# A change to a kernel

A Trainium2 kernel in raw Bass. Each change is traced through the code before it is run; then its result is given, and at the end why.

## The inputs

From the reference program:

~~~python
D_MODEL = 1024
BATCH = 1
SEQ = 1024
DEPTH = 1
GRID_W = 64
N_MIXERS = 3
HEAD_DIM = 64
D_FF = 4 * D_MODEL
D_PLE = 256
NA_HEADS = D_MODEL // HEAD_DIM
NA_KH_MAX = 8
NA_KW = 16
GQA_HEADS = D_MODEL // HEAD_DIM
GQA_KV_HEADS = GQA_HEADS // 4
GQA_GROUP = GQA_HEADS // GQA_KV_HEADS
Q_BLOCK = 128
ROPE_THETA = 10000.0
ML_HEADS = 8
ML_DV = D_MODEL // ML_HEADS
ML_DQK = ML_DV // 2
ML_CHUNK = 64
N_A = (DEPTH + N_MIXERS - 1) // N_MIXERS
N_B = (DEPTH + N_MIXERS - 2) // N_MIXERS
N_C = DEPTH // N_MIXERS
DN_ALPHA = (2 * DEPTH) ** 0.25
DN_BETA = (8 * DEPTH) ** -0.25
EPS = 1e-6
kernel_name = 'hybrid_natten_gqa_mlstm_encoder'
~~~

The reference program's inputs, by name, type and shape:

~~~text
x: float32 [1, 1024, 1024]
p: float32 [1, 1, 1024, 256]
na_w_qkv: float32 [1, 1024, 3072]
na_rpb: float32 [1, 16, 15, 31]
na_w_o: float32 [1, 1024, 1024]
gq_w_qkv: float32 [0, 1024, 1536]
gq_q_norm: float32 [0, 64]
gq_k_norm: float32 [0, 64]
gq_w_o: float32 [0, 1024, 1024]
ml_w_in: float32 [0, 1024, 3104]
ml_b_gates: float32 [0, 32]
ml_norm_g: float32 [0, 1024]
ml_w_o: float32 [0, 1024, 1024]
ln1_g: float32 [1, 1024]
ln1_b: float32 [1, 1024]
w_ff1: float32 [1, 1024, 4096]
w_ff2: float32 [1, 4096, 1024]
ln2_g: float32 [1, 1024]
ln2_b: float32 [1, 1024]
w_ple_gate: float32 [1, 1024, 1024]
w_ple_proj: float32 [1, 256, 1024]
~~~

## The kernel

This version passes the check below. Parts that the changes do not touch are left out, as marked.

~~~python
from contextlib import ExitStack
import numpy as np
import concourse.bass as bass
from concourse import mybir
P = 128
D = 1024
T = 1024
HEAD = 64
HEADS = D // HEAD
PAIRS = HEADS // 2
GRID_W = 64
ROWS = T // GRID_W
KH, KW = 8, 16
GC = 8
GROUPS = T // P
KC = D // P
HALF = 512
# ... lines 18 to 20 left out
PLE = 256
PC = PLE // P
# ... lines 23 to 29 left out
K_, Q_ = range(2)
W_COLUMN = {K_: D, Q_: 0}
# ... lines 32 to 66 stand in the diff
    return [d for d in (-1, 0, 1) if 0 <= g + d < GROUPS]
def runs_of(g):
# ... lines 69 to 75 left out
def pairs_at(g):
    at = [(g // UNITS - 1, g % UNITS + UNITS), (g // UNITS, g % UNITS)]
    return [(j, s) for j, s in at if 0 <= j < PAIRS]
def pv_units_at(s):
    out = []
    for h in range(2):
        for k in range(GROUPS):
# ... lines 83 to 95 stand in the diff
class Shared:
    pass
def aligned(at):
    return (at + 31) // 32 * 32
def build_program(nc, x, p, w_qkv, rpb, w_o, ln1_g, ln1_b, w_ff1, w_ff2, ln2_g, ln2_b, w_gate, w_proj, mask, out):
    with ExitStack() as ctx:
        S = Shared()
        S.raw_at = aligned(nc.sbuf_base)
        S.raw = ctx.enter_context(nc.sbuf_tensor("weight_raw", [P, 4, D], F32))
        S.ident = ctx.enter_context(nc.sbuf_tensor("identity", [P, P], F32))
        S.act_at = aligned(nc.sbuf_base)
        S.act = [ctx.enter_context(nc.sbuf_tensor(f"act_T_{n}", [P, KC, T], F32R)) for n in ("hi", "lo")]
        S.free_at = aligned(nc.sbuf_base)
        KB = 1024
        S.x1_tile = nc.alloc_sbuf_tensor_at("x1_tile", [P, 2, D], F32, offset=S.free_at + 96 * KB)
        S.gate_w = [[nc.alloc_sbuf_tensor_at(f"gate_w_{n}{i}", [P, D], F32R, offset=S.free_at + place * KB)
                     for i, place in enumerate(places)]
                    for n, places in (("hi", (80, 88, 64, 68)), ("lo", (84, 92, 76, 72)))]
        S.ps = [ctx.enter_context(nc.psum_tensor(f"bank{i}", [P, HALF], F32)) for i in range(8)]
        S.oT = nc.dram_tensor("attention_T", [PAIRS, P, T], F32).ap()
        S.v_parts = nc.dram_tensor("v_parts", [PAIRS, P, GROUPS, 2, 2, HEAD], F32)
        S.rpb_rows = nc.dram_tensor("rpb_rows", [GC, HEADS, DR, 3 * GC], F32).ap()
        S.rpb_stored = ctx.enter_context(nc.semaphore("rpb_rows_stored"))
        S.raw_in, S.wo_in, S.ff_in = ([ctx.enter_context(nc.semaphore(f"{n}_raw_in{i}")) for i in range(4)]
                                      for n in ("qkv", "w_o", "mlp"))
        S.x1 = nc.dram_tensor("x_after_attention", [GROUPS, P, D], F32).ap()
        S.x1T = nc.dram_tensor("x1_transposed", [2, 2, P, KC // 2, HALF], F32).ap()
        S.gated = nc.dram_tensor("gate", [GROUPS, P, D], F32).ap()
        S.embedded = nc.dram_tensor("ple_embedding", [GROUPS, P, D], F32).ap()
        S.y0 = nc.dram_tensor("residual_and_ple", [GROUPS, P, D], F32).ap()
        S.hid = nc.dram_tensor("hidden_combinations", [len(PRODUCTS), UNITS1, P, HALF], F32).ap()
        S.out_stored = ctx.enter_context(nc.semaphore("out_stored"))
        S.embed_stored = [ctx.enter_context(nc.semaphore(f"embed_stored{i}")) for i in range(3)]
        S.wo_hi, S.wo_lo = (ctx.enter_context(nc.semaphore(f"w_o_{n}_done")) for n in ("hi", "lo"))
        S.x1_stored = [ctx.enter_context(nc.semaphore(f"x1_stored{i}")) for i in range(2)]
        S.x11 = nc.alloc_sbuf_tensor_at("x1_T_B11", [P, KC // 2, HALF], F32, offset=S.free_at + 56 * KB)[:, :, :]
        S.whole = [nc.alloc_sbuf_tensor_at(f"x1_T_whole{q}", [P, KC // 2, P], F32, offset=at)[:, :, :]
                   for q, at in enumerate((S.free_at + 120 * KB, S.free_at + 124 * KB - 128))]
        S.x1T_stored = ctx.enter_context(nc.semaphore("x1_T_stored"))
        S.y_full, S.y_free, S.x1_ready, S.x1_turned, S.x1_copied, S.x1_lo, S.gate_hi, S.gate_lo = (
            ctx.enter_context(nc.semaphore(n)) for n in ("y_full", "y_free", "x1_ready", "x1_turned", "x1_T_copied",
                                                         "x1_T_lo_done", "gate_w_hi_done", "gate_w_lo_done"))
        S.block = ctx.enter_context(nc.Block())
# ... lines 139 to 149 left out
LAST = PAIRS - 1
LN_STEPS = 6
BLOCK_CHUNKS = 4
def load_rows(sp, S, slot, a, row, rows=1, cols=D, column=0):
    width = a.shape[-1]
    src = bass.AP(a.tensor, a.offset + row * width + column, [[width, P], [P * width, rows], [1, cols]])
    return sp.dma_start(S.raw[:, slot, :].rearrange("p (k n) -> p k n", k=rows), src)
# ... lines 157 to 218 left out
def layer_norm_finish(nc, dve, row, mv, gain, shift, chain, at, deviation, count, ready):
# ... lines 220 to 225 left out
    for h in range(2):
        cols = slice(h * HALF, (h + 1) * HALF)
# ... lines 228 to 230 left out
def attention(nc, S, x, w_qkv, rpb, mask, w_o, p, w_proj, ln_g, ln_b, w_gate):
    with ExitStack() as ctx:
        def sb(name, shape, dt=F32):
            return ctx.enter_context(nc.sbuf_tensor(name, shape, dt))
        def sem(name):
            return ctx.enter_context(nc.semaphore(name))
# ... lines 237 to 262 left out
        proj_full = sem("proj_full")
        proj_free = sem("proj_free")
# ... lines 265 to 268 left out
        score_full = sem("score_full")
        score_done = sem("score_done")
# ... lines 271 to 279 left out
        turned_lo = sem("tile_lo_done")
        pv_done = sem("pv_done")
        low_done = sem("out_low_done")
        out_done = sem("out_done")
# ... lines 284 to 286 left out
        proj_w_lo = sem("w_proj_lo_done")
        p_turned = sem("p_turned")
        p_hi = sem("p_hi_done")
        p_lo = sem("p_lo_done")
        embed_full = sem("embed_full")
        embed_out = sem("embed_out")
# ... lines 293 to 296 left out
        wo_hi, wo_lo = S.wo_hi, S.wo_lo
# ... lines 298 to 300 left out
        o_lo = sem("attention_lo_done")
        y_full, y_free = S.y_full, S.y_free
# ... lines 303 to 324 left out
        def at(name, shape, offset, dt=F32):
# ... lines 326 to 336 left out
        def wo(part, n):
            return S.w[part][:, n, :, :].rearrange("p k n -> p (k n)") if n < 2 else wo_late[n - 2][:, part, :]
# ... lines 339 to 342 left out
            return S.act[part][:, :, HALF + (t + 1) * P:HALF + (t + 2) * P]
        TILES = [(t, t % 2, t // 2) for t in range(GROUPS)]
# ... lines 345 to 351 stand in the diff
            return KC + W_LOWS * (2 * jn + kind) + pieces
        def high_count(kind, jn, pieces=W_HIGHS):
            return KC + W_HIGHS * (2 * jn + kind) + pieces
# ... lines 355 to 364 left out
        def x_chunk(k, t):
            first, tiles = (0, GROUPS) if t is None else (t * (GROUPS // 2), GROUPS // 2)
# ... lines 367 to 373 left out
        proj_ps, score_ps, tile_ps, out_ps = S.ps[0:2], S.ps[2:4], S.ps[4:6], S.ps[6:8]
        Q_SCALE = HEAD ** -0.5
# ... lines 376 to 383 left out
        def p_turns_at(s):
            return [n for n, at_step in enumerate(P_TURN_STEP) if at_step == s]
# ... lines 386 to 390 left out
        def _(sp):
# ... lines 392 to 394 left out
            def load_bias(h, jn):
                for qr in range(ROWS):
                    r0 = min(max(qr - KH // 2, 0), ROWS - KH)
                    start = (2 * jn + h) * DR * 3 * GC + (r0 - qr + KH - 1) * 3 * GC
                    if qr == 0:
                        sp.wait_ge(bias_ready, 2 * jn + h + 1 if jn else 2)
# ... lines 401 to 403 left out
            def k_twice(par, jn):
                for h in range(2):
# ... lines 406 to 412 stand in the diff
                return sp.dma_start(v_raw(k), bass.AP(w_qkv.tensor, w_qkv.offset + V_COLUMN + k * P * 3 * D + c * HALF,
                                                      [[3 * D, P], [1, HALF]]))
            def store_v(n):
                c, g = divmod(n, GROUPS)
                row = 2 * 2 * HEAD
                sp.wait_ge(v_lo, n + 1)
                dst = bass.AP(S.v_parts, (c * (PAIRS // 2) * P * GROUPS + g) * row,
# ... lines 420 to 422 left out
            def load_v(par, jn):
                row = GROUPS * 2 * 2 * HEAD
                sp.dma_start(v_cat[:, par, :, :, :, :].bitcast(F32).rearrange("p g h a d -> p (g h a d)"),
                             bass.AP(S.v_parts, jn * P * row, [[row, P], [1, row]])).then_inc(v_in[par], 16)
# ... lines 427 to 477 left out
            def store_out(j):
                sp.wait_ge(out_done, 4 * j + (4 + 2))
                sp.dma_start(bass.AP(S.oT.tensor, j * P * T, [[T, P], [1, T]]), o_st[:, :]).then_inc(out_stored, 16)
            for j in range(LAST):
                if j + 2 < PAIRS:
                    next_w(K_, j + 2)
                if j == LAST - 1:
                    load_p(1)
                    for k in range(PC):
                        if k:
                            sp.wait_ge(w_lo, low_count(K_, LAST))
                        load_rows(sp, S, k, w_proj, k * P).then_inc(ple_in[k], 16)
# ... lines 490 to 492 left out
                sp.wait_ge(pv_done, UNITS * j + 3)
                load_v(1 - j % 2, j + 1)
                if j + 2 < PAIRS:
                    next_w(Q_, j + 2)
                if j == LAST - 1:
                    sp.wait_ge(w_lo, low_count(Q_, LAST))
                    load_p(0)
# ... lines 500 to 512 stand in the diff
                    place, a = ((gain, ln_g), (shift, ln_b))[LN_LOAD_STEP.index(u)]
                    sp.wait_ge(proj_full, PAIR_GROUPS * PAIRS)
                    src = bass.AP(a.tensor, a.offset, [[0, P], [P, KC], [1, P]])
                    sp.dma_start(place, src).then_inc(ln_in, 16)
                if u in EARLY_LOAD_STEP:
                    i = EARLY_LOAD_STEP.index(u)
                    sp.wait_ge(out_stored, 16 * PAIRS)
                    sp.dma_start(early_raw(i)[:, 0:LAST, :], bass.AP(S.oT.tensor, i * P, [[T, P], [P * T, LAST], [1, P]]))\
                      .then_inc(early_in[i], 16)
# ... lines 522 to 528 stand in the diff
            for i in range(2):
                sp.dma_start(o_raw[:, i, 0:LAST, :],
                             bass.AP(S.oT.tensor, (2 + i) * P, [[T, P], [P * T, LAST], [1, P]])).then_inc(o_in[i], 16)
            sp.wait_ge(out_done, 4 * LAST + (4 + 2))
            for i in range(2):
                sp.dma_start(o_raw[:, i, LAST, :], o_st[:, (2 + i) * P:(3 + i) * P]).then_inc(o_in[i], 16)
            store_out(LAST)
# ... lines 536 to 539 left out
            def load_x(t, par):
                sp.wait_ge(y_free, 2 * t + 2)
# ... lines 542 to 578 left out
        def _(pool):
# ... lines 580 to 584 left out
            def split(kind, jn, i):
                part = slice(i * KC // W_LOWS, (i + 1) * KC // W_LOWS)
                pool.wait_ge(w_hi, high_count(kind, jn, i * W_HIGHS // W_LOWS + 1))
                nc.gpsimd.tensor_tensor(
                    w[1][:, kind, part, :], S.raw[:, kind + 1, :].rearrange("p (k n) -> p k n", k=KC)[:, part, :],
                    w[0][:, kind, part, :].bitcast(F32), ALU.subtract).then_inc(w_lo, 1)
            def normalise(j, u):
                n = P * len(blocks_of(u % GROUPS))
                pool.wait_ge(recip_done, UNITS * j + (u + 1))
                nc.gpsimd.tensor_tensor(prob[:, u % 4, 0:n], prob[:, u % 4, 0:n],
                                        recip[:, u % 4:u % 4 + 1].to_broadcast([P, n]), ALU.mult).then_inc(prob_ready, 1)
# ... lines 596 to 610 left out
            for kind in (K_, Q_):
                for i in range(W_LOWS):
                    split(kind, 0, i)
            pool.wait_ge(mask_loaded, 16)
# ... lines 615 to 631 stand in the diff
                        continue
                    if s == MASK_STEP[h]:
                        pool.wait_ge(score_done, UNITS * (jn - 1) + (GROUPS * (h + 1) + 2))
# ... lines 635 to 640 stand in the diff
                    nc.gpsimd.tensor_tensor(o_part[1][:, par, :, :], o_raw[:, par, :, :],
                                            o_part[0][:, par, :, :].bitcast(F32), ALU.subtract).then_inc(o_lo, 1)
                if t - 2 in GATE_SPLIT_TILE:
                    gate_low(nc, pool, nc.gpsimd, S, GATE_SPLIT_TILE.index(t - 2))
            for each in TILES:
                tile(*each)
        @block.scalar
        def _(act):
# ... lines 649 to 659 stand in the diff
                                     ACT.Copy, scale=Q_SCALE if kind == Q_ else 1.0).then_inc(proj_hi, 1)
            def first_split(k):
                act.wait_ge(*(chunk_there(k) if k else (w_first_in, 16)))
                nc.scalar.activation(w_v[0][0][:, k, :], v_raw(k), ACT.Copy).then_inc(first_hi, 1)
            def second_split(k):
                act.wait_ge(*second_w_there(k))
                nc.scalar.activation(w_v[0][1][:, k, :], v_raw(k), ACT.Copy).then_inc(w_hi, 1)
            def v_high(n):
# ... lines 668 to 670 left out
                nc.scalar.activation(v_place[n % V_PLACES][:, :, 0, :], v_bank(n).rearrange("p (e d) -> p e d", d=HEAD),
                                     ACT.Copy).then_inc(v_hi, 1)
# ... lines 673 to 675 left out
            def turned_tile(j, u):
                g = u % GROUPS
                act.wait_ge(turned, UNITS * j + (u + 1))
                act.wait_ge(pv_done, UNITS * j + (u + 1))
                for first, count in runs_of(g):
                    at = first - blocks_of(g)[0]
                    last = nc.scalar.activation(pT_part(pT[0], g, first, count),
                                                tile_ps[u % 2][:, at * P:(at + count) * P].rearrange(
                                                    "p (b q) -> p b q", b=count), ACT.Copy)
                last.then_inc(turned_hi, 1)
            def softmax_exp(j, u):
                g = u % GROUPS
                n = P * len(blocks_of(g))
                act.wait_ge(score_done, UNITS * j + (u + 1 + 2))
# ... lines 690 to 692 left out
            def out_low(j, h, b):
                act.wait_ge(pv_done, UNITS * j + (GROUPS * h + (5 if b == 0 else 8) + 3))
                act.wait_ge(out_done, 4 * j + (2 * h + b + 1))
                nc.scalar.activation(o_low[0:HEAD, b, :], out_ps[b][HEAD:P, :], ACT.Copy).then_inc(low_done, 1)
            def proj_work(s):
                if s in PROJ_STEP:
                    k = PROJ_STEP.index(s)
                    act.wait_ge(proj_full, PAIR_GROUPS * PAIRS - 1)
# ... lines 701 to 707 stand in the diff
                act.wait_ge(embed_full, u + 1)
                if u == 2:
                    act.wait_ge(bias_ready, 2 * PAIRS + 2)
                if u >= 3:
# ... lines 712 to 729 stand in the diff
                    nc.scalar.activation(early_part(0, t)[:, 0:LAST, :], early_raw(t)[:, 0:LAST, :], ACT.Copy)\
                        .then_inc(early_hi, 1)
                if s == LAST_SPLIT_STEP:
                    act.wait_ge(out_done, 4 * LAST + (3 + 2))
                    for t in range(2):
                        nc.scalar.activation(early_part(0, t)[:, LAST, :], o_st[:, t * P:(t + 1) * P], ACT.Copy)\
# ... lines 736 to 746 left out
            for n in range(V_TILES):
# ... lines 748 to 751 left out
                if n == GROUPS:
# ... lines 753 to 764 stand in the diff
                j, s = divmod(g, UNITS)
# ... lines 766 to 789 stand in the diff
                act.wait_ge(y_full, 2 * t + 2)
                nc.scalar.activation(o_part[0][:, par, :, :], o_raw[:, par, :, :], ACT.Copy).then_inc(o_hi, 1)
            def tile(t, par, nth):
                if t < GROUPS - 2:
                    split(t + 2, par, nth + 1)
                if t in GATE_SPLIT_TILE:
                    i = GATE_SPLIT_TILE.index(t)
# ... lines 797 to 808 left out
            for each in TILES:
# ... lines 810 to 817 stand in the diff
                if kind == Q_:
                    low = nc.vector.scalar_tensor_tensor(out=q_st[other, par, h, cols], in0=src, scalar=Q_SCALE,
                                                         in1=q_st[own, par, h, cols].bitcast(F32), op0=ALU.mult,
                                                         op1=ALU.subtract)
# ... lines 822 to 829 stand in the diff
                                        ALU.subtract).then_inc(first_lo, 1)
# ... lines 831 to 845 left out
            def turned_tile(j, u):
                dve.wait_ge(turned_hi, UNITS * j + (u + 1))
                g = u % GROUPS
                for first, count in runs_of(g):
                    at = first - blocks_of(g)[0]
                    last = nc.vector.tensor_tensor(
                        pT_part(pT[1], g, first, count),
                        tile_ps[u % 2][:, at * P:(at + count) * P].rearrange("p (b q) -> p b q", b=count),
                        pT_part(pT[0], g, first, count).bitcast(F32), ALU.subtract)
                last.then_inc(turned_lo, 1)
            def add_bias(j, u):
# ... lines 857 to 864 left out
                dve.wait_ge(score_full, UNITS * j + (u + 1))
                dve.wait_ge(exp_done, UNITS * j + (u + 1))
                nc.vector.memset(spare[:, u % 2:u % 2 + 1], 0.0)
                nc.vector.tensor_tensor_reduce(out=score[:, u % 2, 0:n], in0=score_ps[u % 2][:, 0:n], in1=table,
                                               scale=-1.0, scalar=3e38, op0=ALU.add, op1=ALU.min,
                                               accum_out=nmax[:, u % 4:u % 4 + 1]).then_inc(score_done, 1)
            def invert_total(j, u):
                dve.wait_ge(exp_done, UNITS * j + (u + 1 + 2))
                nc.vector.reciprocal(recip[:, u % 4:u % 4 + 1], total[:, u % 4:u % 4 + 1]).then_inc(recip_done, 1)
            def out_sum(j, h, b):
                if h == 0 and b == 0:
                    dve.wait_ge(out_stored, 16 * j + 16)
                dve.wait_ge(low_done, 4 * j + (2 * h + b + 1))
# ... lines 878 to 884 stand in the diff
            for k in range(2):
# ... lines 886 to 888 left out
            for k in range(2, KC):
                first_split(k)
                x_low(k, 0)
# ... lines 892 to 900 stand in the diff
                                        early_part(0, t)[:, 0:LAST, :].bitcast(F32), ALU.subtract).then_inc(early_lo, 1)
            def wo_low(n):
                dve.wait_ge(wo_hi, n + 1)
                nc.vector.tensor_tensor(wo(1, n), S.raw[:, n % 4, :], wo(0, n).bitcast(F32), ALU.subtract).then_inc(wo_lo, 1)
            def proj_low(k):
                dve.wait_ge(proj_w_hi, k + 1)
                nc.vector.tensor_tensor(S.act[1][:, 2 * k:2 * k + 2, 0:HALF], S.raw[:, k, :].rearrange("p (h n) -> p h n", h=2),
                                        S.act[0][:, 2 * k:2 * k + 2, 0:HALF].bitcast(F32), ALU.subtract).then_inc(proj_w_lo, 1)
            def p_low(n):
                dve.wait_ge(p_hi, n + 1)
                nc.vector.tensor_tensor(pT_place(1, n), p_bank(n)[:, :], pT_place(0, n).bitcast(F32),
                                        ALU.subtract).then_inc(p_lo, 1)
            def last_low():
                for t in range(2):
                    dve.wait_ge(o_hi, t + 1)
                    nc.vector.tensor_tensor(early_part(1, t)[:, LAST, :], o_st[:, t * P:(t + 1) * P],
                                            early_part(0, t)[:, LAST, :].bitcast(F32), ALU.subtract).then_inc(o_lo, 1)
# ... lines 918 to 946 stand in the diff
                dve.wait_ge(tile_x_in[par], 16 * nth + 16)
                dve.wait_ge(x1_stored[par], 16 * nth + 16)
                for h in range(2):
                    cols = slice(h * HALF, (h + 1) * HALF)
                    dve.wait_ge(y_full, 2 * t + (h + 1 + 4))
                    nc.vector.scalar_tensor_tensor(out=row[:, cols], in0=xin[:, par, cols], scalar=ALPHA,
                                                   in1=S.ps[2 * par + h][:, :], op0=ALU.mult, op1=ALU.add)\
                        .then_inc(y_free, 1)
                    dve.wait_ge(y_free, 2 * t + (h + 1 + 4))
# ... lines 956 to 961 left out
            for each in TILES:
# ... lines 963 to 975 stand in the diff
                                          S.act[ap][:, k, t * HALF:(t + 1) * HALF],
                                          start=(i == 0), stop=(i == GROUP_MMS - 1))
                    if i == GROUP_MMS - 1:
                        mm.then_inc(proj_full, 1)
# ... lines 980 to 1021 left out
            def turn_p(j, u):
                pe.wait_ge(prob_ready, UNITS * j + (u + 1))
                pe.wait_ge(turned_lo, UNITS * j + (u + 1))
# ... lines 1025 to 1028 left out
            def scores(par, j, u):
                h, g = u // GROUPS, u % GROUPS
# ... lines 1031 to 1040 stand in the diff
                                          k_st[part][:, par, h, cols], start=(part == 0), stop=(part == 1))
                mm.then_inc(score_full, 1)
            def weigh_v(par, j, nth, h, k):
                u = GROUPS * h + min(k + 1, GROUPS - 1)
                pe.wait_ge(turned_lo, UNITS * j + (u + 1 + 2))
                if k == 0:
                    if h == 0:
                        pe.wait_ge(v_in[par], 16 * nth + 16)
                    pe.wait_ge(out_done, 4 * j + (2 * h + 1))
                if k == 3:
                    pe.wait_ge(out_done, 4 * j + (2 * h + 2))
# ... lines 1052 to 1063 left out
                            stop=(part == 1 and k == (4 if b == 0 else 7)), skip_group_check=True)
                mm.then_inc(pv_done, 1)
# ... lines 1066 to 1075 stand in the diff
                mm.then_inc(p_turned, 1)
            def embed(u):
# ... lines 1078 to 1085 stand in the diff
                    for n, (wp, ap) in enumerate(PASSES):
                        mm = nc.tensor.matmul(embed_bank(u)[:, :],
                                              pT_place(ap, 2 * (t // 4) + k)[:, (t % 4) * P:(t % 4 + 1) * P],
                                              proj_part(wp, k, half), start=(k == 0 and n == 0), stop=(k == PC - 1 and n == 2))
                mm.then_inc(embed_full, 1)
# ... lines 1091 to 1123 left out
            for k in range(1, KC - TAIL):
                for n in range(FIRST_TILES):
# ... lines 1126 to 1128 left out
                    if n == 4 and k == KC - TAIL - 1:
                        for half in range(2):
                            turn_x(k + 2, half)
                    first_products(n, k)
            for n in range(FIRST_TILES):
                for k in range(KC - TAIL, KC):
                    first_products(n, k)
# ... lines 1136 to 1159 stand in the diff
            early_products(1, 0, 6)
            early_products(0, 2 * LAST, 2 * KC)
            early_products(1, 6, 2 * KC)
            def tile(t, par, nth):
                if t >= 2:
                    pe.wait_ge(o_lo, t + (1 + 2))
                    for h in range(2):
                        pe.wait_ge(y_free, 2 * t + (h + 1))
# ... lines 1168 to 1179 left out
UNIT = 2 * P
# ... lines 1181 to 1206 left out
def mlp(nc, S, w_ff1, w_ff2, ln_g, ln_b, w_gate, out):
    with ExitStack() as ctx:
        def at(name, shape, offset, dt=F32):
            return nc.alloc_sbuf_tensor_at(name, shape, dt, offset=offset)
        def sem(name):
            return ctx.enter_context(nc.semaphore(name))
# ... lines 1213 to 1331 left out
        def piece(n):
            block, t = (A11, A12, A22, A21)[n // PAIR_TILES], n % PAIR_TILES
            return t + PAIR_TILES * (block in (A12, A22)), int(block in (A21, A22))
        def w1_raw(u, q):
            half = S.raw[:, 2 * (u % 2):2 * (u % 2) + 2, :].rearrange("p a (k n) -> p (a k) n", n=UNIT)
# ... lines 1337 to 1399 left out
        def _(sp):
            def load_w1(u):
# ... lines 1402 to 1405 left out
                half = S.raw[:, 2 * (u % 2):2 * (u % 2) + 2, :].rearrange("p a (k n) -> p (a k) n", n=UNIT)
# ... lines 1407 to 1411 left out
            def store_sigmoid(n):
                t, half = piece(n)
                sp.wait_ge(sigmoid, n + 1)
                sp.dma_start(S.gated[t][:, half * HALF:(half + 1) * HALF], gated[n % 4]).then_inc(sig_stored, 16)
            def load_piece(n):
                t, half = piece(n)
                cols = slice(half * HALF, (half + 1) * HALF)
# ... lines 1419 to 1426 left out
            def store_piece(n):
                t, half = piece(n)
# ... lines 1429 to 1470 left out
            def load_y(q):
                first = PAIR_TILES * (q in (A21, A22))
                src = bass.AP(S.y0.tensor, first * P * D + HALF * (q in (A12, A22)), [[D, P], [P * D, PAIR_TILES], [1, HALF]])
                cols = slice(HALF * (q in (A12, A22)), HALF * (q in (A12, A22)) + HALF)
# ... lines 1475 to 1553 left out
        def _(act):
# ... lines 1555 to 1570 left out
            def x_high(i, t):
                cols = slice(t * P, (t + 1) * P)
# ... lines 1573 to 1742 left out
            def normalise(t):
                act.wait_ge(affine, 2 * t + 2)
                nc.scalar.activation(y[:, t, :], y[:, t, :], ACT.Identity, bias=mv[:, t, 5:6],
                                     scale=mv[:, t, 4:5]).then_inc(normalised, 1)
# ... lines 1747 to 1785 left out
        def _(dve):
            nc.vector.memset(eps[:, :], EPS)
            def x_low(i, t):
                cols = slice(t * P, (t + 1) * P)
# ... lines 1790 to 1805 left out
            def last_low(b):
                dve.wait_ge(last_hi, LAST_PARTS.index(b) + 1)
                nc.vector.tensor_tensor(last_part(1, b), b_sum[:, b, :, :], last_part(0, b).bitcast(F32),
                                        ALU.subtract).then_inc(last_lo, 1)
# ... lines 1810 to 1830 left out
            def x_sum(i, t):
                cols = slice(t * P, (t + 1) * P)
# ... lines 1833 to 2329 left out
~~~

## The check

Each version is built for the chip and then run in the instruction-level simulator with its race detector on. The run must end, and the outputs must be finite and agree with the reference within bounds. A version can fail by a data race, a semaphore race, a deadlock, NaN or inf, wrong values, a read of memory that it has not written, or a refusal by the build. The simulator fills memory that was never written with NaN and refuses most reads of bytes that still belong to an earlier tile.

## Change 1, to the kernel above

~~~diff
--- before.py
+++ after.py
@@ -32,35 +32,35 @@
 V_COLUMN = 2 * D
 PASSES = ((0, 0), (0, 1), (1, 0))
 UNITS = 2 * GROUPS
-NORMAL, TURN, PARTS, WEIGH = 2, 3, 4, 5
+TURN, LOW, WEIGH = 2, 3, 4
 STEPS = PAIRS * UNITS + WEIGH + 1
 GROUP_MMS = KC * len(PASSES)
 PAIR_GROUPS = 4
 FILL = PAIR_GROUPS * GROUP_MMS
 STEP_FILL = FILL // UNITS
-HALF_FILL = GROUP_MMS // STEP_FILL
-EVAC_STEP = [(HALF_FILL * (gi + 1), HALF_FILL * (gi + 1) + 1) for gi in range(PAIR_GROUPS)]
+LAG = 2
+AHEAD = FILL - LAG * STEP_FILL
 V_HALVES = 2
 V_TILES = V_HALVES * GROUPS
 FIRST_TILES = 6
 V_PLACES = 4
 W_HIGHS, W_LOWS = 2, 4
-Q_HIGH_STEP = (2, 6)
-K_HIGH_STEP = (10, 14)
-Q_LOW_STEP = (3, 4, 7, 8)
-K_LOW_STEP = (11, 12, 15, 16)
-MASK_STEP, COPY_STEP = (9, 1), (13, 5)
+HIGH_STEP = {K_: (13, 16), Q_: (5 + UNITS, 8 + UNITS)}
+LOW_STEP = {K_: (14, 15, 17, 18), Q_: (6 + UNITS, 7 + UNITS, 9 + UNITS, 10 + UNITS)}
+MASK_STEP, COPY_STEP = (11, 3), (12, 4)
 PROJ_STEP, PROJ_LOW_STEP = (0, 1), (1, 2)
-P_TURN_STEP = (1, 2, 3, 4)
-EMBED_AT = {5: 1, 6: 1, 7: 1, 8: 2, 9: 1, 10: 2, 11: 1, 12: 2, 13: 1, 14: 2, 15: 2}
-WO_SPLIT_STEP = (5, 6, 7, 9, 11, 12, 16, 17)
-WO_LOAD_STEP = {4: 4, 5: 5, 7: 6, 8: 7}
+P_TURN_STEP = (0, 2, 6, 7)
+EMBED_AT = {4: 1, 5: 2, 6: 1, 8: 2, 9: 2, 10: 1, 11: 2, 12: 1, 13: 2, 14: 1, 15: 1}
+WO_HIGH_STEP = (4, 6, 8, 10, 12, 14, 16, 17)
+WO_LOW_STEP = (6, 8, 10, 12, 14, 16, 17, 18)
+WO_LOAD_STEP = {2: 4, 4: 5, 8: 6, 10: 7}
+OUT_STORE_STEP, THIRD_WO_STEP = 3, 4
 EARLY_SPLIT_STEP, EARLY_LOW_STEP = (13, 14), (14, 16)
-EARLY_LOAD_STEP = (2, 3)
+EARLY_LOAD_STEP = (6, 7)
 LN_LOAD_STEP = (11, 13)
 EARLY_PRODUCTS = {16: 2, 17: 3, 18: 3, 19: 3, 20: 3}
 EARLY_ORDER = [(0, 0), (1, 0), (0, 1), (1, 1)] + [(k, h) for k in range(2, KC) for h in range(2)]
-LAST_SPLIT_STEP = 20
+LAST_SPLIT_STEP = 19
 GATE_LOAD_TILE = (1, 1, 4, 5)
 GATE_SPLIT_TILE = (2, 3, 5)
 def blocks_of(g):
@@ -83,13 +83,18 @@
             if s == GROUPS * h + min(k + 1, GROUPS - 1) + WEIGH:
                 out.append((h, k))
     return out
-def out_evac_at(j, s):
-    steps = {(h, b): GROUPS * h + WEIGH + (10 if b else 6) for h in range(2) for b in range(2)}
+def out_low_at(j, s):
+    steps = {(h, b): GROUPS * h + WEIGH + (8 if b else 5) for h in range(2) for b in range(2)}
     if j == PAIRS - 1:
-        steps[1, 1] = GROUPS + WEIGH + 8
+        steps[1, 1] = GROUPS + WEIGH + 7
     return [at for at in steps if steps[at] == s]
-def evacs_at(s):
-    return [(gi, h) for gi in range(PAIR_GROUPS) for h in range(2) if EVAC_STEP[gi][h] == s]
+def evacs_at(g):
+    at = [((jn, gi, h), UNITS * (jn - 1) + GROUP_MMS // STEP_FILL * (gi + 1) + LAG + h)
+          for jn in range(PAIRS) for gi in range(PAIR_GROUPS) for h in range(2)]
+    return [which for which, step in at if step == g]
+def pieces_at(steps, g):
+    return [(kind, jn, i) for jn in range(1, PAIRS) for kind in steps for i, step in enumerate(steps[kind])
+            if UNITS * (jn - 2) + step == g]
 def embeds_at(s):
     first = sum(EMBED_AT[i] for i in EMBED_AT if i < s)
     return range(first, first + EMBED_AT.get(s, 0))
@@ -345,7 +350,7 @@
         def proj_part(part, k, half):
             return S.act[part][:, 2 * k + half, 0:HALF]
         def p_bank(n):
-            return proj_ps[n % 2]
+            return proj_ps[n == 3]
         WARM = (4, 4)
         TAIL = 2
         def low_count(kind, jn, pieces=W_LOWS):
@@ -406,7 +411,7 @@
                     own, other = slice(HEAD * h, HEAD * (h + 1)), slice(HEAD * (1 - h), HEAD * (2 - h))
                     for part in range(2):
                         if h == 0 and part == 0:
-                            sp.wait_ge(proj_free, PAIR_GROUPS * jn + (2 + 2))
+                            sp.wait_ge(proj_free, 2 * PAIR_GROUPS * jn + (4 + 4))
                         sp.dma_start(k_st[part][other, par, h, :].bitcast(F32),
                                      k_st[part][own, par, h, :].bitcast(F32)).then_inc(k_doubled, 16)
             def load_w_v(k, c):
@@ -500,13 +505,13 @@
                 k_twice(1 - j % 2, j + 1)
                 if j + 2 < PAIRS:
                     load_bias(0, j + 2)
-            for n in range(4):
-                if n < PC:
-                    sp.wait_ge(proj_w_lo, n + 1)
-                else:
-                    sp.wait_ge(p_turned, 2 * (n - 1))
-                load_rows(sp, S, n, w_o, n * P).then_inc(S.wo_in[n], 16)
-            store_out(LAST - 1)
+            def load_wo(n):
+                load_rows(sp, S, n % 4, w_o, n * P).then_inc(S.wo_in[n % 4], 16)
+            for n in range(PC):
+                sp.wait_ge(proj_w_lo, n + 1)
+                load_wo(n)
+            sp.wait_ge(p_turned, 2)
+            load_wo(2)
             for u in range(2 * GROUPS):
                 t, half = divmod(u, 2)
                 if u in LN_LOAD_STEP:
@@ -522,7 +527,12 @@
                 if u in WO_LOAD_STEP:
                     n = WO_LOAD_STEP[u]
                     sp.wait_ge(wo_lo, n - 3)
-                    load_rows(sp, S, n % 4, w_o, n * P).then_inc(S.wo_in[n % 4], 16)
+                    load_wo(n)
+                if u == OUT_STORE_STEP:
+                    store_out(LAST - 1)
+                if u == THIRD_WO_STEP:
+                    sp.wait_ge(p_turned, 4)
+                    load_wo(3)
                 sp.wait_ge(embed_out, u + 1)
                 sp.dma_start(S.embedded[t, :, half * HALF:(half + 1) * HALF], embed_place(u)).then_inc(embed_stored[u % 3], 16)
             sp.wait_ge(score_full, UNITS * PAIRS)
@@ -615,17 +625,31 @@
             for h in range(2):
                 mask_bias(h, 16 * ROWS)
                 copy_bias(h)
-            for i in range(W_LOWS):
-                split(K_, 1, i)
-            for g in range(PAIRS * UNITS + NORMAL):
-                if g >= NORMAL:
-                    normalise(*divmod(g - NORMAL, UNITS))
+            for g in range(-UNITS, 0):
+                for piece in pieces_at(LOW_STEP, g):
+                    split(*piece)
+            def wo_high(n, half):
+                cols = slice(half * HALF, (half + 1) * HALF)
+                if half == 0:
+                    if n == 0:
+                        pool.wait_ge(proj_full, PAIR_GROUPS * PAIRS)
+                    elif n == 2:
+                        pool.wait_ge(score_full, UNITS * LAST)
+                    elif n == 5:
+                        pool.wait_ge(pv_done, UNITS * LAST + 3)
+                    elif n == 6:
+                        pool.wait_ge(score_full, UNITS * PAIRS)
+                    pool.wait_ge(S.wo_in[n % 4], 16 * (n // 4 + 1))
+                copied = nc.gpsimd.tensor_copy(wo(0, n)[:, cols], S.raw[:, n % 4, cols])
+                if half:
+                    copied.then_inc(wo_hi, 1)
+            for g in range(STEPS):
                 j, s = divmod(g, UNITS)
-                for jo, so in pairs_at(g):
-                    if jo + 1 < PAIRS and so in Q_LOW_STEP:
-                        split(Q_, jo + 1, Q_LOW_STEP.index(so))
-                    if jo + 2 < PAIRS and so in K_LOW_STEP:
-                        split(K_, jo + 2, K_LOW_STEP.index(so))
+                last = g - UNITS * LAST
+                if g < PAIRS * UNITS:
+                    normalise(j, s)
+                for piece in pieces_at(LOW_STEP, g):
+                    split(*piece)
                 for h in range(2):
                     jn = j + 1 - h
                     if not 0 < jn < PAIRS:
@@ -635,6 +659,9 @@
                         mask_bias(h, 16 * ROWS * (jn + 1))
                     if s == COPY_STEP[h]:
                         copy_bias(h)
+                for half in range(2):
+                    if last - half in WO_HIGH_STEP:
+                        wo_high(WO_HIGH_STEP.index(last - half), half)
             def tile(t, par, nth):
                 if t >= 2:
                     pool.wait_ge(o_hi, t + 1)
@@ -649,11 +676,13 @@
             def split(kind, jn, i):
                 part = slice(i * KC // W_HIGHS, (i + 1) * KC // W_HIGHS)
                 act.wait_ge(S.raw_in[kind], 16 * jn + 16)
+                if jn:
+                    act.wait_ge(proj_full, PAIR_GROUPS * (jn - 1) + 2 * (kind + 1))
                 nc.scalar.activation(w[0][:, kind, part, :],
                                      S.raw[:, kind + 1, :].rearrange("p (k n) -> p k n", k=KC)[:, part, :],
                                      ACT.Copy).then_inc(w_hi, 1)
-            def evac(par, jn, gi, h):
-                kind, t = gi // 2, gi % 2
+            def evac(jn, gi, h):
+                par, kind, t = jn % 2, gi // 2, gi % 2
                 dst, rows = (q_st if kind == Q_ else k_st[0]), slice(HEAD * h, HEAD * (h + 1))
                 act.wait_ge(proj_full, PAIR_GROUPS * jn + (gi + 1))
                 nc.scalar.activation(dst[rows, par, h, t * HALF:(t + 1) * HALF], proj_ps[gi % 2][rows, :],
@@ -701,7 +730,7 @@
                     act.wait_ge(ple_in[k], V_STORED + 16)
                     nc.scalar.activation(S.act[0][:, 2 * k:2 * k + 2, 0:HALF],
                                          S.raw[:, k, :].rearrange("p (h n) -> p h n", h=2), ACT.Copy).then_inc(proj_w_hi, 1)
-                for n in p_turns_at(s - 1):
+                for n in p_turns_at(s):
                     act.wait_ge(p_turned, n + 1)
                     nc.scalar.activation(pT_place(0, n), p_bank(n)[:, :], ACT.Copy).then_inc(p_hi, 1)
             def embedded(u):
@@ -712,18 +741,6 @@
                     act.wait_ge(embed_stored[u % 3], 16 * (u // 3))
                 nc.scalar.activation(embed_place(u), embed_bank(u)[:, :], ACT.Copy).then_inc(embed_out, 1)
             def last_pair_work(s):
-                if s in WO_SPLIT_STEP:
-                    n = WO_SPLIT_STEP.index(s)
-                    if n == 0:
-                        act.wait_ge(proj_full, PAIR_GROUPS * PAIRS)
-                    elif n == 2:
-                        act.wait_ge(score_full, UNITS * LAST)
-                    elif n == 5:
-                        act.wait_ge(pv_done, UNITS * LAST + 3)
-                    elif n == 6:
-                        act.wait_ge(score_full, UNITS * PAIRS)
-                    act.wait_ge(S.wo_in[n % 4], 16 * (n // 4 + 1))
-                    nc.scalar.activation(wo(0, n), S.raw[:, n % 4, :], ACT.Copy).then_inc(wo_hi, 1)
                 if s in EARLY_SPLIT_STEP:
                     t = EARLY_SPLIT_STEP.index(s)
                     act.wait_ge(early_in[t], V_LOADED + 16)
@@ -753,12 +770,11 @@
                     for kind in (K_, Q_):
                         for i in range(W_HIGHS):
                             split(kind, 0, i)
-            for gi in range(PAIR_GROUPS):
-                for h in range(2):
-                    evac(0, 0, gi, h)
-                if gi == 1:
-                    for i in range(W_HIGHS):
-                        split(K_, 1, i)
+            for g in range(-UNITS, 0):
+                for which in evacs_at(g):
+                    evac(*which)
+                for piece in pieces_at(HIGH_STEP, g):
+                    split(*piece)
             for i in range(V_PLACES):
                 act.wait_ge(v_stored[i], V_STORED)
             for g in range(STEPS):
@@ -766,24 +782,18 @@
                 last = g - UNITS * LAST
                 for u in embeds_at(last - 1):
                     embedded(u)
-                if 0 <= g - PARTS < PAIRS * UNITS:
-                    turned_tile(*divmod(g - PARTS, UNITS))
-                for jo, so in pairs_at(g):
-                    for h, b in out_evac_at(jo, so):
-                        out_low(jo, h, b)
-                for jo, so in pairs_at(g):
-                    if jo + 1 < PAIRS:
-                        for gi, h in evacs_at(so):
-                            evac(1 - jo % 2, jo + 1, gi, h)
-                proj_work(last)
                 if g < PAIRS * UNITS:
                     softmax_exp(j, s)
-                if j + 1 < PAIRS and s in Q_HIGH_STEP:
-                    act.wait_ge(proj_full, PAIR_GROUPS * j + PAIR_GROUPS)
-                    split(Q_, j + 1, Q_HIGH_STEP.index(s))
-                if j + 2 < PAIRS and s in K_HIGH_STEP:
-                    act.wait_ge(proj_full, PAIR_GROUPS * j + (PAIR_GROUPS + 2))
-                    split(K_, j + 2, K_HIGH_STEP.index(s))
+                if 0 <= g - TURN < PAIRS * UNITS:
+                    turned_tile(*divmod(g - TURN, UNITS))
+                for jo, so in pairs_at(g):
+                    for h, b in out_low_at(jo, so):
+                        out_low(jo, h, b)
+                for which in evacs_at(g):
+                    evac(*which)
+                for piece in pieces_at(HIGH_STEP, g):
+                    split(*piece)
+                proj_work(last)
                 last_pair_work(last)
             def split(t, par, nth):
                 act.wait_ge(o_in[par], 16 * (nth + 1))
@@ -810,8 +820,8 @@
                 tile(*each)
         @block.vector
         def _(dve):
-            def evac(par, jn, gi, h):
-                kind, cols = gi // 2, slice(gi % 2 * HALF, (gi % 2 + 1) * HALF)
+            def evac(jn, gi, h):
+                par, kind, cols = jn % 2, gi // 2, slice(gi % 2 * HALF, (gi % 2 + 1) * HALF)
                 own, other = slice(HEAD * h, HEAD * (h + 1)), slice(HEAD * (1 - h), HEAD * (2 - h))
                 src = proj_ps[gi % 2][own, :]
                 dve.wait_ge(proj_hi, 2 * PAIR_GROUPS * jn + (2 * gi + h + 1))
@@ -822,8 +832,7 @@
                 else:
                     low = nc.vector.tensor_tensor(k_st[1][own, par, h, cols], src, k_st[0][own, par, h, cols].bitcast(F32),
                                                   ALU.subtract)
-                if h:
-                    low.then_inc(proj_free, 1)
+                low.then_inc(proj_free, 1)
             def first_split(k):
                 dve.wait_ge(first_hi, k + 1)
                 nc.vector.tensor_tensor(w_v[1][0][:, k, :], v_raw(k), w_v[0][0][:, k, :].bitcast(F32),
@@ -878,7 +887,7 @@
                 nc.vector.tensor_tensor(o_st[HEAD * h:HEAD * (h + 1), b * HALF:(b + 1) * HALF],
                                         out_ps[b][0:HEAD, :], o_low[0:HEAD, b, :], ALU.add).then_inc(out_done, 1)
             nc.vector.memset(score[:, 0, 0:P], 0.0).then_inc(first_step, 1)
-            for credit, n in ((proj_free, 2), (score_done, 2), (turned_lo, 2), (out_done, 2), (y_free, 4),
+            for credit, n in ((proj_free, 4), (score_done, 2), (turned_lo, 2), (out_done, 2), (y_free, 4),
                               (o_lo, 2)):
                 dve.sem_inc(credit, n)
             first_copy()
@@ -892,9 +901,9 @@
                 x_low(k, 1)
             for n in range(V_TILES):
                 v_low(n)
-            for gi in range(PAIR_GROUPS):
-                for h in range(2):
-                    evac(0, 0, gi, h)
+            for g in range(-UNITS, 0):
+                for which in evacs_at(g):
+                    evac(*which)
             def early_low(t):
                 dve.wait_ge(early_hi, t + 1)
                 nc.vector.tensor_tensor(early_part(1, t)[:, 0:LAST, :], early_raw(t)[:, 0:LAST, :],
@@ -918,29 +927,28 @@
             for g in range(STEPS):
                 j, s = divmod(g, UNITS)
                 last = g - UNITS * LAST
-                if 0 <= g - NORMAL < PAIRS * UNITS:
-                    invert_total(*divmod(g - NORMAL, UNITS))
-                if 0 <= g - PARTS < PAIRS * UNITS:
-                    turned_tile(*divmod(g - PARTS, UNITS))
-                for jo, so in pairs_at(g):
-                    for h, b in out_evac_at(jo, so):
-                        out_sum(jo, h, b)
                 if g < PAIRS * UNITS:
                     add_bias(j, s)
-                for jo, so in pairs_at(g):
-                    if jo + 1 < PAIRS:
-                        for gi, h in evacs_at(so):
-                            evac(1 - jo % 2, jo + 1, gi, h)
+                if 0 <= g - LOW < PAIRS * UNITS:
+                    turned_tile(*divmod(g - LOW, UNITS))
+                if last - 1 == LAST_SPLIT_STEP:
+                    last_low()
+                for jo, so in pairs_at(g - 1):
+                    for h, b in out_low_at(jo, so):
+                        out_sum(jo, h, b)
+                if g:
+                    for which in evacs_at(g - 1):
+                        evac(*which)
                 if last in PROJ_LOW_STEP:
                     proj_low(PROJ_LOW_STEP.index(last))
                 for n in p_turns_at(last - 1):
                     p_low(n)
-                if last - 1 in WO_SPLIT_STEP:
-                    wo_low(WO_SPLIT_STEP.index(last - 1))
                 if last in EARLY_LOW_STEP:
                     early_low(EARLY_LOW_STEP.index(last))
-                if last == LAST_SPLIT_STEP:
-                    last_low()
+                if last in WO_LOW_STEP:
+                    wo_low(WO_LOW_STEP.index(last))
+                if g < PAIRS * UNITS:
+                    invert_total(j, s)
             dve.wait_ge(ln_in, 16 + 32)
             def tile(t, par, nth):
                 row = x1[:, par, :]
@@ -963,13 +971,13 @@
                 tile(*each)
         @block.tensor
         def _(pe):
-            def project(par, jn, first, last):
+            def project(first, last):
                 for m in range(first, last):
-                    gi, i = divmod(m, GROUP_MMS)
+                    jn, gi, i = m // FILL, m % FILL // GROUP_MMS, m % GROUP_MMS
                     kind, t = gi // 2, gi % 2
                     k, (wp, ap) = i // len(PASSES), PASSES[i % len(PASSES)]
                     if i == 0:
-                        pe.wait_ge(proj_free, PAIR_GROUPS * jn + (gi + 1))
+                        pe.wait_ge(proj_free, 2 * PAIR_GROUPS * jn + (2 * gi + 2))
                     if t == 0 and i % (GROUP_MMS // W_LOWS) == 0:
                         pe.wait_ge(w_lo, low_count(kind, jn, i * W_LOWS // GROUP_MMS + 1))
                     mm = nc.tensor.matmul(proj_ps[gi % 2][:, :], w[wp][:, kind, k, :],
@@ -1031,10 +1039,9 @@
                 keys = blocks_of(g)
                 cols = slice((g + keys[0]) * P, (g + keys[-1] + 1) * P)
                 if u == 0:
-                    pe.wait_ge(proj_free, PAIR_GROUPS * j + (3 + 2))
                     pe.wait_ge(k_doubled, 64 * j + 64)
-                if u == GROUPS // 2:
-                    pe.wait_ge(proj_free, PAIR_GROUPS * j + (4 + 2))
+                if g % (GROUPS // 2) == 0:
+                    pe.wait_ge(proj_free, 2 * PAIR_GROUPS * j + (2 * (2 + g // 4) + h + 1 + 4))
                 pe.wait_ge(score_done, UNITS * j + (u + 1))
                 for part in range(2):
                     mm = nc.tensor.matmul(score_ps[u % 2][:, 0:P * len(keys)], q_st[:, par, h, g * P:(g + 1) * P],
@@ -1066,10 +1073,12 @@
             def turn_p_rows(n):
                 c, th = n % 2, n // 2
                 pe.wait_ge(ple_in[2 + th], V_STORED + 64)
-                if n < 2:
-                    pe.wait_ge(proj_free, PAIR_GROUPS * PAIRS + n + 1)
-                else:
-                    pe.wait_ge(p_lo, n - 1)
+                if n == 0:
+                    pe.wait_ge(proj_free, 2 * PAIR_GROUPS * PAIRS + 2)
+                elif n == 1:
+                    pe.wait_ge(p_lo, 1)
+                else:
+                    pe.wait_ge(embed_out, n + 1)
                 for i in range(4):
                     mm = nc.tensor.transpose(p_bank(n)[:, i * P:(i + 1) * P],
                                              S.raw[:, 2 + th, i * PLE + c * P:i * PLE + (c + 1) * P], S.ident[:, :])
@@ -1078,8 +1087,11 @@
                 t, half = divmod(u, 2)
                 if u == 0:
                     pe.wait_ge(proj_w_lo, PC)
-                if u < 2:
-                    pe.wait_ge(p_lo, u + 3)
+                    pe.wait_ge(p_lo, 2)
+                elif u == 1:
+                    pe.wait_ge(proj_free, 2 * PAIR_GROUPS * PAIRS + 4)
+                elif u in (4, 5):
+                    pe.wait_ge(p_lo, u - 1)
                 else:
                     pe.wait_ge(embed_out, u - 1)
                 for k in range(PC):
@@ -1136,24 +1148,23 @@
             for n in range(FIRST_TILES, V_TILES):
                 v_tile(n)
             pe.wait_ge(v_lo, GROUPS + 2)
-            project(0, 0, 0, FILL)
+            project(0, AHEAD)
             pe.wait_ge(v_lo, V_TILES)
             for g in range(STEPS):
                 j, s = divmod(g, UNITS)
                 last = g - UNITS * LAST
-                if j + 1 < PAIRS:
-                    project(1 - j % 2, j + 1, STEP_FILL * s, STEP_FILL * (s + 1))
-                for n in p_turns_at(last):
-                    turn_p_rows(n)
                 if g < PAIRS * UNITS:
                     scores(j % 2, j, s)
-                for u in embeds_at(last):
-                    embed(u)
                 if 0 <= g - TURN < PAIRS * UNITS:
                     turn_p(*divmod(g - TURN, UNITS))
                 for jo, so in pairs_at(g):
                     for h, k in pv_units_at(so):
                         weigh_v(jo % 2, jo, jo // 2, h, k)
+                project(min(AHEAD + STEP_FILL * g, PAIRS * FILL), min(AHEAD + STEP_FILL * (g + 1), PAIRS * FILL))
+                for u in embeds_at(last):
+                    embed(u)
+                for n in p_turns_at(last):
+                    turn_p_rows(n)
                 if last in EARLY_PRODUCTS:
                     done = sum(EARLY_PRODUCTS[i] for i in EARLY_PRODUCTS if i < last)
                     early_products(0, done, done + EARLY_PRODUCTS[last])
~~~

### Trace

**Step 1. Hunks in order.**
- Constants: NORMAL and PARTS go. TURN=2, LOW=3, WEIGH=4, LAG=2, AHEAD=96-12=84. New weight, bias, PLE and W_o step tables.
- `evacs_at`, `pieces_at`: schedules on global steps; `out_low_at` on a pair's own steps.
- `p_bank`: n=3 in proj bank 1, others in bank 0.
- `k_twice`: `proj_free` counts each half.
- SP tail: W_o loads, `store_out(LAST-1)` at u=3, slot 3 load at u=4.
- Pool: normalise has no lag; `wo_high` copies move here from ACT.
- ACT: split waits on `proj_full`; order changes; W_o copies removed.
- DVE: `proj_free` incremented per half, credit 4; order changes.
- PE: `project` runs across pairs; `scores`, `turn_p_rows`, `embed` waits change.

**Step 2. `proj_free` arithmetic.** Credit 4, eight increments per pair, in order (gi,h).
- `project` waits 8jn+2gi+2. For jn=0: gi=0 needs 2, gi=1 needs 4, both met by credit; gi=2 needs 6, both halves of gi=0.
- For jn=1, gi=0 needs 10, so six evacuations: bank 0 free after pair 0's gi=2.
- `k_twice` waits 8jn+8: four evacuations, all of K.
- `scores` waits `8j + 2*(2+g//4)+h+1+4`: g=0,h=0 gives five evacuations (gi=2,h=0); g=4,h=1 gives eight.

Only DVE increments this semaphore, so each count names one set of evacuations.

**Step 3. Does the projection pipeline close?** `GROUP_MMS // STEP_FILL`=4.
- Pair 0: ACT evacuates gi=0 at -10,-9, gi=1 at -6,-5, gi=2 at -2,-1, gi=3 at 2,3. PE finishes gi=3 at g=1 (84+12=96). DVE takes gi=3 at 3,4. Scores u=4 at g=4 need (3,0), done at DVE 3.
- Middle pair jn: gi=0 starts at 16(jn-1)+2; gi=2 starts at +10, when gi=0 left bank 0 at DVE +7,+8.
- Last: jn=7 gi=2 is taken by DVE at last=-1,0 and gi=3 at 3,4. The `min` bounds give empty ranges after last=1.

ACT on half h=1 may overlap DVE on h=0 in one bank. They use rows 64–127 and 0–63; the Trainium skill's PSUM page puts collisions per bank and 32-partition quadrant, so these are apart.

**Step 4. Weight splits.** K high is at 16(jn-2)+13,16, low at +14,15,17,18; Q high +21,24, low +22,23,25,26. Increment order is K1,Q1,K2,Q2, which matches `low_count`.
- PE starts K at +18 and takes one quarter per step; the last quarter is needed at +21. Q starts at +26, with its first quarter ready at +22.
- Overwrite: `act.wait_ge(proj_full, PAIR_GROUPS * (jn - 1) + 2 * (kind + 1))`: K jn=1 needs 2, so both K tiles of pair 0 are finished; Q needs 4. Pool's low write waits `w_hi`, so the same order covers `w[1]`.
- First trip: ACT splits K1 at -3 and 0, Pool at -2,-1,1,2; PE needs them from g=2.

The wait in `next_w` is left out; nothing printed contradicts it.

**Step 5. Softmax chain.** At step g, DVE bias, ACT exp, DVE `invert_total` at the end, Pool normalise. PE `turn_p(g-2)` needs Pool g-2. ACT high of g-2 is at g, DVE low at g+1, PE weigh at g+2.
- ACT's `pv_done` wait for unit u leaves u-2 weighings after the credit of 3. Unit 6 needs four; PE reaches k=3 at step 9, whereas ACT asks at step 8. Recount: k=3 belongs to unit 4, whose step is 4+4=8, so it is met in step 8.
- That weighing waits DVE's low of unit 4 at step 7. No cycle.
- `recip[u%4]` and `total` are still four deep.

**Step 6. Output halves.** ACT low at 8h+9 and 8h+12, DVE one step later; last (1,1) at 19, DVE 20, the final step (STEPS=133, last=20).
- b=0 waits five weighings, done at step 8h+9; b=1 waits eight, done at 8h+11.
- At step 20 `last_low` precedes the (1,1) sum. It needs `o_hi` from ACT step 19, which needs three sums; the third is at DVE 18. It reads columns 0–255, all b=0. Not circular.

**Step 7. PLE banks.** `embed_bank` is left out; the waits fit u%2.
- n=0 waits proj_free 66: six of pair 7's evacuations, bank 0 free. n=1, same bank, waits p_lo 1. u=0 waits p_lo 2.
- u=1 waits 68, so bank 1 is empty. u=2,3 wait embed_out 1,2.
- n=2 waits embed_out 3 (u=2 out of bank 0), n=3 waits 4 (u=3 out of bank 1). u=4,5 wait p_lo 3,4; u=6 waits embed_out 5.
- u=8 onward reads pT 2,3, already awaited by u=4,5.
- ACT writes pT 0 at last=0 while gi=3 still reads columns 512–1023 of `S.act`. `pT_place` is left out. Embeds read it until step 15 while `early_part` fills columns 640–895 at 13 and 14, so a 512-wide place is unlikely to be in the second half. For the first half, `proj_full` 31 is awaited just before.

**Step 8. SP tail deadlock?**
- u=2 waits wo_lo 1 (DVE 6, from Pool 4,5). u=3 waits all of pair 6's sums (DVE 9). u=4 waits wo_lo 2 (DVE 8) and p_turned 4 (PE 7).
- ACT's embedded(5) at step 9 needs store 2: free after DVE 6. embedded(6) at step 10 needs store 3: free after DVE 9. DVE's sum (7,0,0) at step 10 waits that `store_out`; it is queued behind nothing later than DVE 9.
- u=8 waits wo_lo 3 (DVE 10) and embedded(11) at step 13 needs store 8. u=10 waits wo_lo 4 (DVE 12), needed by embedded(13) at step 14.
- Early loads at u=6,7 wait out_stored 128: seven stores plus the credit of 16 that `out_sum` implies.

The chain advances at each link.

**Step 9. W_o on Pool.** `tensor_copy` SBUF to SBUF touches no PSUM, and Pool already writes F32R storage, `w[1]`, in `split`. The removed waits all reappear at half 0: proj_full 32, score_full 112, pv_done 115, score_full 128, wo_in. Half 1 follows on the same queue.
- At last=17, half 0 of n=7 precedes half 1 of n=6; `wo_hi` still rises for 6 then 7.
- `wo_low(n)` waits n+1, after both halves. DVE 17 needs Pool 17, which waits wo_in[3] 32 from u=10.
- The semaphore fires only for half 1. Core k owns the same partitions in both halves and completion joins all cores (Trainium skill, GPSIMD engine reference), so both halves are covered.
- Slot reload: slots 0,1 after `proj_w_lo`, slots 2,3 after p_turned 2,4, later ones after wo_lo n-3.

**Step 10. Bias.** Mask at 11 and 3, copy at 12 and 4. Mask waits score_done for units 7 and 15, already past; readers begin at units 16 and 8. embedded(2) at step 6 waits bias_ready 18, last copy at Pool step 4.

**Step 11. Weighing.** No fault follows from the printed lines. The riskiest new access is the transposes for n=2,3 among live embed banks, closed by `pe.wait_ge(embed_out, n + 1)` and `pe.wait_ge(p_lo, u - 1)`. Remaining doubt lies in left-out waits, chiefly `pT_place` and any unseen `proj_free` use; a race would be the likeliest failure. The forecast is a pass.

Verdict before the run: it passes the check (chance of passing: 77 in 100).

### Result

The version passed the check.

## Why change 1 passed

A near version failed with a semaphore race:

~~~text
SemaphoreRace: Pool (I-1231) increments semaphore 175:attention_lo_done from 4 to 5 and is not ordered after SP (I-655)'s wait for it >= 4, which can be met by DVE (I-3911) (incremented it to 4) and also by this update: on hardware the wait may pass after either.
~~~

From that version to this one:

~~~diff
--- before.py
+++ after.py
@@ -932,4 +932,6 @@
                 if 0 <= g - LOW < PAIRS * UNITS:
                     turned_tile(*divmod(g - LOW, UNITS))
+                if last - 1 == LAST_SPLIT_STEP:
+                    last_low()
                 for jo, so in pairs_at(g - 1):
                     for h, b in out_low_at(jo, so):
@@ -944,6 +946,4 @@
                 if last in EARLY_LOW_STEP:
                     early_low(EARLY_LOW_STEP.index(last))
-                if last - 1 == LAST_SPLIT_STEP:
-                    last_low()
                 if last in WO_LOW_STEP:
                     wo_low(WO_LOW_STEP.index(last))
~~~

The point most easily broken is the hand-over of `o_lo` (`attention_lo_done`) from DVE to Pool. DVE adds a credit of 2, then two increments in `last_low()`, making 4; Pool's tile loop adds the next. The message says that an SP wait for >= 4, on a line not printed, could be met by DVE's fourth increment or by Pool's.

In this version `if last - 1 == LAST_SPLIT_STEP:` runs `last_low()` at last = 20, before `out_sum(LAST, 1, 1)` in the same step. Both increments therefore precede the last `out_done`. SP's `sp.wait_ge(out_done, 4 * LAST + (4 + 2))` counts all four sums; the copies into `o_raw` follow, then ACT's split, then Pool's wait on `o_hi`. So Pool cannot increment before DVE has made 4.

The near version calls `last_low()` after that sum. The last `out_done` then no longer implies DVE's two increments: SP can pass its wait on it and send the copies while they are still to come, and the message finds Pool's increment not ordered after SP's wait. In the kernel before the change, the sum came at last = 21 and `last_low()` at 20, so `last_low()` came first there too. The deciding rule is the message's: a wait that one increment meets must not also be open to a second that is ordered neither after the wait nor after the increments the wait counted; here DVE's 4 is certain once SP has passed that `out_done` wait.

On a chip. No chip run of this version is shown, and a pass in the simulator leaves that open.

The trace in hindsight. The forecast was right, but its pass rests on other risks. Step 6 saw that "At step 20 last_low precedes the (1,1) sum" and used it only against deadlock; no step counted `o_lo`, the semaphore of the near failure.

Step 8 is false in "all of pair 6's sums (DVE 9)". Pair 6's (1,1) has ACT step 20, which is last = 4, and DVE's sum is at last = 5. "store 3: free after DVE 9" falls too: the queue reaches it after DVE 6, from u = 2's `wo_lo` wait. No deadlock follows either way.

Step 4 (`next_w`), step 7 (`pT_place`, `embed_bank`) and step 8 (the `out_stored` credit) leaned on unprinted lines; the pass settles those doubts for the checker only.

To carry over. When a reschedule puts two formerly separate steps into one and a semaphore passes from one engine to another, check that the first engine's last compute increments still precede, in its own queue, the compute increment that releases the second engine's increments (as `out_done` does here), or that those increments are ordered after the wait that counts the first engine's.
